# Even layer: earlier spatial-gating matmuls, new places for the gate's weights, bias and mixed tiles, reordered Scalar and Vector work

A Trainium2 kernel in raw Bass, reviewed for correctness before it was run.

## The reference

~~~python
import jax, jax.numpy as jnp
from jax import lax
import numpy as np
D_MODEL = 1024
BATCH = 1
SEQ = 256
DEPTH = 2
N_GMLP_GROUPS = 8
GMLP_GROUP_DIM = 64
GMLP_WIDTH = N_GMLP_GROUPS * GMLP_GROUP_DIM
CHUNK = 128
N_SB_HEADS = 8
SB_HEAD_DIM = 64
SB_WIDTH = N_SB_HEADS * SB_HEAD_DIM
SB_BLOCK = 128
EVEN_IN_WIDTH = 2 * GMLP_WIDTH + 3 * SB_WIDTH
EVEN_MIX_WIDTH = GMLP_WIDTH + SB_WIDTH
CONV_WIDTH = D_MODEL
CONV_K = 3
N_GROUPS = 4
EXPERTS_PER_GROUP = 8
N_EXPERTS = N_GROUPS * EXPERTS_PER_GROUP
EXPERT_TOP_K = 2
EXPERT_FF = 512
EPS = 1e-6
N_EVEN = (DEPTH + 1) // 2
N_ODD = DEPTH // 2
kernel_name = "hybrid_gmlp_stickbreak_shortconv_hmoe"
def rms_norm(x, gain):
    xf = x.astype(jnp.float32)
    y = xf * lax.rsqrt(jnp.mean(xf * xf, axis=-1, keepdims=True) + EPS)
    return (y * gain.astype(jnp.float32)).astype(x.dtype)
def chunked_spatial_gating(u, v, w_s, b_s, v_gain):
    b, s, g, d = v.shape
    v = rms_norm(v, v_gain)
    causal = jnp.tril(jnp.ones((CHUNK, CHUNK), dtype=bool))
    w = jnp.where(causal[None], w_s, jnp.zeros_like(w_s)).astype(v.dtype)
    vc = v.reshape(b, s // CHUNK, CHUNK, g, d)
    mixed = jnp.einsum('gts,bnsgd->bntgd', w, vc) + b_s.T.astype(v.dtype)[None, None, :, :, None]
    return u * mixed.reshape(b, s, g, d)
def stick_breaking_attention(q, k, v):
    b, s, h, d = q.shape
    nb = s // SB_BLOCK
    scale = d ** -0.5
    qb = q.reshape(b, nb, SB_BLOCK, h, d).transpose(1, 0, 2, 3, 4)
    kpos = jnp.arange(s)
    def block(args):
        qi, i = args
        z = jnp.einsum('bthd,bshd->bhts', qi, k).astype(jnp.float32) * scale
        qpos = i * SB_BLOCK + jnp.arange(SB_BLOCK)
        causal = kpos[None, :] < qpos[:, None]
        log_beta = jax.nn.log_sigmoid(z)
        log_keep = jnp.where(causal, jax.nn.log_sigmoid(-z), 0.0)
        suffix = lax.cumsum(log_keep, axis=3, reverse=True) - log_keep
        a = jnp.where(causal, jnp.exp(log_beta + suffix), 0.0)
        return jnp.einsum('bhts,bshd->bthd', a.astype(v.dtype), v)
    out = lax.map(block, (qb, jnp.arange(nb)))
    return out.transpose(1, 0, 2, 3, 4).reshape(b, s, h, d)
def short_conv_mixer(p, conv_w):
    gate_b, gate_c, h = jnp.split(p, 3, axis=-1)
    y = gate_c * h
    conv = lax.conv_general_dilated(
        y, conv_w.astype(y.dtype)[:, None, :],
        window_strides=(1,), padding=[(CONV_K - 1, 0)],
        dimension_numbers=('NWC', 'WIO', 'NWC'),
        feature_group_count=CONV_WIDTH)
    return gate_b * conv
def hierarchical_moe(x, w_router_group, w_router_expert, w_gate, w_up, w_down):
    b, s, d = x.shape
    t = x.reshape(-1, d)
    group_prob = jax.nn.softmax((t @ w_router_group).astype(jnp.float32), axis=-1)
    top_gp, top_g = lax.top_k(group_prob, 1)
    top_gp, top_g = top_gp[:, 0], top_g[:, 0]
    expert_logits = jnp.einsum('td,gde->tge', t, w_router_expert).astype(jnp.float32)
    sel_logits = jnp.take_along_axis(expert_logits, top_g[:, None, None], axis=1)[:, 0]
    top_el, top_e = lax.top_k(sel_logits, EXPERT_TOP_K)
    top_ep = jax.nn.softmax(top_el, axis=-1)
    expert_idx = top_g[:, None] * EXPERTS_PER_GROUP + top_e
    weights = top_gp[:, None] * top_ep
    combine = jnp.sum(jax.nn.one_hot(expert_idx, N_EXPERTS, dtype=jnp.float32) * weights[..., None], axis=1)
    combine = combine.astype(t.dtype)
    out = jnp.zeros_like(t)
    for e in range(N_EXPERTS):
        h = jax.nn.silu(t @ w_gate[e]) * (t @ w_up[e])
        out = out + combine[:, e:e + 1] * (h @ w_down[e])
    return out.reshape(b, s, d)
def setup_inputs(seed: int = 0) -> dict:
    key = jax.random.key(seed)
    ks = jax.random.split(key, 18)
    f32 = jnp.float32
    nrm = lambda k, shape, scale: jax.random.normal(k, shape, f32) * scale
    return {
        "x": jax.random.normal(ks[0], (BATCH, SEQ, D_MODEL), f32),
        "even_w_in": nrm(ks[1], (N_EVEN, D_MODEL, EVEN_IN_WIDTH), D_MODEL ** -0.5),
        "even_w_out": nrm(ks[2], (N_EVEN, EVEN_MIX_WIDTH, D_MODEL), EVEN_MIX_WIDTH ** -0.5),
        "gmlp_w_s": nrm(ks[3], (N_EVEN, N_GMLP_GROUPS, CHUNK, CHUNK), CHUNK ** -0.5),
        "gmlp_b_s": 1.0 + nrm(ks[4], (N_EVEN, N_GMLP_GROUPS, CHUNK), 0.1),
        "gmlp_v_gain": 1.0 + nrm(ks[5], (N_EVEN, N_GMLP_GROUPS, GMLP_GROUP_DIM), 0.05),
        "odd_w_in": nrm(ks[6], (N_ODD, D_MODEL, 3 * CONV_WIDTH), D_MODEL ** -0.5),
        "odd_conv_w": nrm(ks[7], (N_ODD, CONV_K, CONV_WIDTH), CONV_K ** -0.5),
        "odd_w_out": nrm(ks[8], (N_ODD, CONV_WIDTH, D_MODEL), CONV_WIDTH ** -0.5),
        "norm_mix": 1.0 + nrm(ks[9], (DEPTH, D_MODEL), 0.05),
        "norm_ffn": 1.0 + nrm(ks[10], (DEPTH, D_MODEL), 0.05),
        "router_group": nrm(ks[11], (DEPTH, D_MODEL, N_GROUPS), D_MODEL ** -0.5),
        "router_expert": nrm(ks[12], (DEPTH, N_GROUPS, D_MODEL, EXPERTS_PER_GROUP), D_MODEL ** -0.5),
        "w_gate": nrm(ks[13], (DEPTH, N_EXPERTS, D_MODEL, EXPERT_FF), D_MODEL ** -0.5),
        "w_up": nrm(ks[14], (DEPTH, N_EXPERTS, D_MODEL, EXPERT_FF), D_MODEL ** -0.5),
        "w_down": nrm(ks[15], (DEPTH, N_EXPERTS, EXPERT_FF, D_MODEL), EXPERT_FF ** -0.5),
        "norm_final": 1.0 + nrm(ks[16], (D_MODEL,), 0.05),
    }
def reference(x, even_w_in, even_w_out, gmlp_w_s, gmlp_b_s, gmlp_v_gain,
              odd_w_in, odd_conv_w, odd_w_out, norm_mix, norm_ffn,
              router_group, router_expert, w_gate, w_up, w_down, norm_final):
    b, s, _ = x.shape
    for l in range(DEPTH):
        h = rms_norm(x, norm_mix[l])
        i = l // 2
        if l % 2 == 0:
            p = h @ even_w_in[i]
            u, v, q, k, vv = jnp.split(
                p, [GMLP_WIDTH, 2 * GMLP_WIDTH, 2 * GMLP_WIDTH + SB_WIDTH,
                    2 * GMLP_WIDTH + 2 * SB_WIDTH], axis=-1)
            u = jax.nn.gelu(u, approximate=False).reshape(b, s, N_GMLP_GROUPS, GMLP_GROUP_DIM)
            v = jax.nn.gelu(v, approximate=False).reshape(b, s, N_GMLP_GROUPS, GMLP_GROUP_DIM)
            a_out = chunked_spatial_gating(u, v, gmlp_w_s[i], gmlp_b_s[i], gmlp_v_gain[i])
            heads = lambda t: t.reshape(b, s, N_SB_HEADS, SB_HEAD_DIM)
            b_out = stick_breaking_attention(heads(q), heads(k), heads(vv))
            mix = jnp.concatenate([a_out.reshape(b, s, GMLP_WIDTH),
                                   b_out.reshape(b, s, SB_WIDTH)], axis=-1) @ even_w_out[i]
        else:
            mix = short_conv_mixer(h @ odd_w_in[i], odd_conv_w[i]) @ odd_w_out[i]
        x = x + mix
        x = x + hierarchical_moe(rms_norm(x, norm_ffn[l]), router_group[l], router_expert[l],
                                 w_gate[l], w_up[l], w_down[l])
    return rms_norm(x, norm_final)
_drawn_inputs = setup_inputs
def setup_inputs(seed=0):
    import zlib
    import numpy as np
    out = dict(_drawn_inputs(seed))
    spreads = {}
    factors = {}
    for name, (base, spread) in spreads.items():
        noise = np.random.default_rng([zlib.crc32(name.encode()), seed]).standard_normal(out[name].shape)
        drawn = base * np.exp(spread * noise) if base else spread * noise
        out[name] = __import__('jax').numpy.asarray(drawn.astype(out[name].dtype))
    for name, factor in factors.items():
        out[name] = (out[name] * factor).astype(out[name].dtype)
    return out
~~~

## The kernel before

This version passed the check below.

Parts that the change does not touch are left out, as marked.

~~~python
from contextlib import ExitStack, contextmanager
import concourse.bass as bass
from concourse import mybir
F32 = mybir.dt.float32
F32R = mybir.dt.float32r
BF16 = mybir.dt.bfloat16
I32 = mybir.dt.int32
ALU = mybir.AluOpType
ACT = mybir.ActivationFunctionType
AX_X = mybir.AxisListType.X
P = 128
D = 1024
S = 256
TT = S // P
K = D // P
HK = K // 2
HD = 64
NH = 8
G = 4
EG = 8
NE = G * EG
FF = 512
CAP = 32
NP = P // CAP
FP = FF // NP
DP = D // NP
CONV = 3
RANKS = 256
EPS = 1e-6
BIG = 1e30
LINEAR = 40.0
RING = 9
LAG = 2
SLOT = 4096
TRI = 3
TURNS = NE // TRI
MAX_MORE = (S - 1) // CAP
MAX_TOTAL = 2 * S // CAP
L_EVEN = 0
EARLY = 2
RING_FIRST = (0, 1, 3)
MIDDLE = 5
PAUSE = MIDDLE * TRI - 1
SPARE_XG = 1
PER_MOE = 3 * NE - 3
L_MOE = [7, 7 + PER_MOE + 9]
L_ODD = 7 + PER_MOE
L_GAIN = L_MOE[1] + PER_MOE
HOLE = L_ODD + 8
FINE = 4 * TRI
LAST_TWO = (NE - 2, NE - 1)
ROLLED = FINE // TRI
QUARTERS = [range(2 * q, 2 * q + 2) for q in range(4)]
HALVES = [range(HK * h, HK * (h + 1)) for h in range(2)]
PIECES = [range(k, k + 1) for k in range(K)]
OPENING = PIECES[0:4] + QUARTERS[2:]
SPLIT = [L_EVEN + i for i in range(7)] + [L_ODD + i for i in range(8)]
# ... lines 58 to 65 left out
SINGLE = [z for z in SPLIT if z not in (L_EVEN, L_EVEN + 1, L_ODD)]
# ... lines 67 to 73 left out
WHOLE = [(layer, expert) for layer in range(2) for expert in range(NE) if is_whole(expert)]
# ... lines 75 to 88 left out
def trunk(nc, x_in, even_first, even_second, even_w_in, even_w_out, gmlp_w_s, gmlp_b_s, columns,
          odd_first, odd_w_in, odd_w_out, norm_gains, router, expert_weights_in, last_down, norm_final, out):
    with ExitStack() as ctx:
        def sb(name, cols, dt=F32, rows=P):
            return ctx.enter_context(nc.sbuf_tensor(name, [rows, cols], dt))
        def sem(name):
            return ctx.enter_context(nc.semaphore(name))
        def sb_halves(name, cols, pieces=1):
            with ExitStack() as first:
                halves = [first.enter_context(nc.sbuf_tensor(f"{name}_halves{i}", [P, cols // pieces], F32R))
# ... lines 99 to 107 left out
        low_hi, low_lo = scr_halves[:, 3584:4096], scr_halves[:, 3072:3584]
        vsq = scr[:, 3584:4096]
        xb = scr[:, :]
        m, m_halves = sb_halves("m", 5128)
# ... lines 112 to 114 left out
                 ((scr[:, 0:2048], scr[:, 2048:4096]), (aux[:, :], m[:, 3080:5128])))
        opening = ring[:, SLOT + SLOT // 2:3 * SLOT].rearrange("p (k c) -> p k c", k=K)
        x_raw, w_raw = opening[:, :, 0:S], opening[:, :, S:S + 512]
        xT = m[:, 0:2048].rearrange("p (k t) -> p k t", k=K)
        squares = m[:, 2056:3080]
        hT_hi = scr_halves[:, 0:2048].rearrange("p (k t) -> p k t", k=K)
        hT_lo = [w.rearrange("p (k t) -> p k t", k=K) for w in (aux_halves[:, :], scr_halves[:, 2048:4096])]
        mix_hi = [w.rearrange("p (j t) -> p j t", j=K) for w in (scr_halves[:, 0:2048], aux_halves[:, :])]
        mix_lo = [w.rearrange("p (j t) -> p j t", j=K) for w in (aux_halves[:, :], m_halves[:, 3080:5128])]
        uT_flat = m[:, 0:1024]
        uT = uT_flat.rearrange("p (j t) -> p j t", j=4)
        v = m[:, 1024:2048].rearrange("p (t c) -> p t c", t=TT)
        qT = m[:, 2048:3072].rearrange("p (j t) -> p j t", j=4)
        kT = m[:, 3072:4096].rearrange("p (j t) -> p j t", j=4)
        vv = m[:, 4096:5120].rearrange("p (t c) -> p t c", t=TT)
        ws = m[:, 2048:3072].rearrange("p (g s) -> p g s", g=NH)
        bs = m[:, 3072:3584].rearrange("p (j t) -> p j t", j=4)
        cbuf = m[:, 0:1024].rearrange("p (j t) -> p j t", j=4)
        PAD = CONV - 1
        ybuf = m[:, 1024:1024 + 4 * (S + PAD)].rearrange("p (j t) -> p j t", j=4)
        cv = m[:, 2056:3080].rearrange("p (j t) -> p j t", j=4)
        rdiag = m[:, 2560:2560 + TT * P].rearrange("p (t c) -> p t c", t=TT)
        used_m = [0]
        def temp(cols):
            at = used_m[0]
            used_m[0] += cols
            assert used_m[0] <= 3080
            return m[:, at:at + cols]
        xg = temp(TRI * K * CAP).rearrange("p (i k c) -> p i k c", i=TRI, k=K)
        last_hhT = xg[:, TRI - 1, 0:4, :].rearrange("p k c -> p (k c)")
        sel = temp(TT * TRI * CAP).rearrange("p (t c) -> p t c", t=TT)
        wsel = temp(TT * P).rearrange("p (t c) -> p t c", t=TT)
# ... lines 147 to 152 left out
        TAIL = 6
# ... lines 154 to 163 left out
        HALO = NE // 2
# ... lines 165 to 189 left out
        psum = ctx.enter_context(nc.psum_tensor("psum", [P, 8, 512], F32))
        bank = [psum[:, i, :] for i in range(8)]
        score = [psum[:, 0, :], psum[:, 1, :], psum[:, 2:4, 0:S]]
        GU, YB, XB, BB = bank[4], bank[5], bank[6], bank[7]
# ... lines 194 to 304 left out
        def _(sp):
            def load(n, src, dst):
                sp.dma_start(dst, src).then_inc(landed[place(n)], 16)
            def fill(n, src, dst):
                former = n - RING
                if is_split(former + LAG):
                    former += LAG
                if former >= 0:
                    sp.wait_ge(*used_up(former))
                load(n, src, dst)
            def piece_of(flat, ks, width):
                run = flat[P * width * ks.start:P * width * ks.stop]
                return run.rearrange("(p k f) -> p k f", p=P, f=width)
            def load_piece(n, src, part, landed_of):
                ks = pieces(n)[part]
                sp.dma_start(wide(n)[:, ks.start:ks.stop, :], piece_of(src, ks, 512)).then_inc(landed_of[part], 16)
            def load_early(l, i, part, parts):
                w = matrix(l, EARLY, i)
# ... lines 323 to 327 left out
            def load_spare(l):
                sp.wait_ge(*((y_ready, after(l - 1, EARLY)) if l else used_up(L_EVEN)))
                sp.dma_start(spare, matrix(l, EARLY, 2)).then_inc(spare_landed, 16)
            def matrix(l, e, mat):
                w = expert_weights_in[l, e][:, SLOT * mat:SLOT * (mat + 1)]
# ... lines 333 to 342 left out
            def whole(l, e, i, former):
                at = third(l, (i - 1) % TRI)
                sp.wait_ge(y_ready, after(l, former))
                sp.dma_start(ring[:, SLOT * 3 * at:SLOT * 3 * (at + 1)], expert_weights_in[l, e]).then_inc(whole_landed[at], 16)
            def turns(l, start, stop):
                with sp.Fori(start, stop) as b:
                    for i in range(TRI):
                        whole(l, b * TRI + i, i, b * TRI + (i - TRI))
            def overflow(l):
                X = xs[l]
                sp.wait_ge(extra_ready, l + 1)
                with further(sp) as each:
                    with each() as (e, r, n):
                        for mat in range(3):
                            sp.wait_ge(X[("done", "gate", "gu")[mat]], n)
                            src = matrix(l, e, mat)
                            if mat < 2:
                                dst = xb.rearrange("p (k f) -> p k f", k=K)
                            else:
                                dst = xb.rearrange("p (j d) -> p j d", j=4)
                            sp.dma_start(dst, src).then_inc(X["landed"], 16)
            def experts(l):
                if l:
                    first(l, 2, 2)
                    load_spare(l)
                first(l, 0, 0)
                first(l, 0, 1)
                if l == 0:
                    load_spare(l)
                first(l, 0, 2)
                first(l, 1, 0)
                if l == 0:
                    first(l, 1, 1)
                sp.wait_ge(*((even_lo, 6), (pb_ready, 4))[l])
                load_early(l, 0, 0, 1)
                first(l, 1, 2 - l)
                first(l, 2, 1 - l)
                load_early(l, 1, 0, 2)
                first(l, 1 + (l == 0), 2 * l)
                first(l, 2, 2 - l)
                load_early(l, 1, 1, 2)
                for e in range(EARLY + 2, FINE):
                    second(l, e)
                for i in range(TRI):
                    e = FINE + i
                    whole(l, e, i, e - TRI)
                turns(l, ROLLED + 1, MIDDLE + 1)
                overflow(l)
                turns(l, MIDDLE + 1, TURNS)
# ... lines 392 to 397 left out
                n = entry(l, NE - 1)
                sp.wait_ge(*used_up(n + 2 - RING))
                for j in range(NP):
                    sp.dma_start(tall(n + 2)[:, j, :], last_down[l, j]).then_inc(quarter_landed[j], 16)
            for i, ks in enumerate(OPENING):
                sp.dma_start(opening[:, ks.start:ks.stop, :], piece_of(even_first, ks, S + 512)).then_inc(first_landed[i], 16)
            for i in range(len(QUARTERS)):
                load_piece(L_EVEN + 1, even_second, i, quarter_landed)
                if i == 0:
                    for t in range(TT):
                        sp.dma_start(x[:, t, :], x_in[0, t * P:(t + 1) * P, :]).then_inc(x_loaded[t], 16)
            fill(L_EVEN + 2, even_w_in[4], wide(L_EVEN + 2))
            sp.dma_start(rw, router).then_inc(router_loaded, 16)
            sp.dma_start(colsT[:, :], columns).then_inc(columns_loaded, 16)
            for n, c in ((3, 1), (4, 0)):
                fill(L_EVEN + n, even_w_in[c], wide(L_EVEN + n))
# ... lines 414 to 416 left out
            for n, c in enumerate((2, 4, 0, 3, 5, 1)):
                if n == 0:
                    sp.wait_ge(*used_up(L_ODD - RING))
                    for i in range(len(QUARTERS)):
                        load_piece(L_ODD, odd_first, i, first_landed)
# ... lines 422 to 426 left out
            fill(L_GAIN, norm_final.partition_broadcast(P), slot(L_GAIN)[:, 0:D])
            sp.wait_ge(scaled, 1)
            sp.dma_start(out[0, 0:P, :], fin[:, 0, :]).then_inc(out_stored, 16)
            sp.wait_ge(out_stored, 16 * TT)
        @block.gpsimd
        def _(pool):
# ... lines 433 to 469 left out
        def _(act):
# ... lines 471 to 477 left out
            preloads = [0]
            def preload(func):
                act.activation(junk[:, preloads[0]:preloads[0] + 1], eps[:, 0:1], func)
                preloads[0] += 1
# ... lines 482 to 555 left out
            def even():
                L = L_EVEN
                def hi(i):
                    for half in range(2):
                        weight_hi(L + i, half)
# ... lines 561 to 564 left out
                act.activation(nones_r[:, :], nones[:, :], ACT.Copy)
                hi(2)
                hi(3)
                LATE = 2
                def piece(i):
                    return att[i].rearrange("p (b t) -> p b t", b=2) if i == LATE else att[i]
                def logs(g):
                    for i in (LATE, 0, 1):
                        act.wait_ge(clip_ready, 3 * g + (i + 1) % 3 + 1)
                        ins = act.activation(att[i], att[i], ACT.Exp)
                        if i != 1:
                            link(ins)
                    link(ins)
                    for i in (LATE, 0, 1):
                        act.activation(att[i], att[i], ACT.Ln, bias=1.0).then_inc(ln_ready, 1)
                    act.wait_ge(sp_ready, 3 * g + 1)
                    act.activation(low_hi, att[LATE], ACT.Copy).then_inc(low_hi_made, 1)
                def weights(g):
                    for i in (0, 1, LATE):
                        act.wait_ge(s_ready, 3 * g + i + 1)
                        act.activation(piece(i), score[i], ACT.Exp).then_inc(a_ready, 1)
                logs(0)
                hi(4)
                weights(0)
                for t in range(TT):
                    act.wait_ge(v_ready, t + 1)
                    act.activation(v[:, t, :], bank[6 + t][:, :], ACT.Gelu, scale=rstd[:, t:t + 1]).then_inc(v_gelu, 1)
                act.wait_ge(ssv_ready, 1)
                act.activation(ssv[:, :], ssv[:, :], ACT.Sqrt, bias=eps[:, 0:1], scale=1.0 / HD).then_inc(stdv_ready, 1)
                act.wait_ge(z_ready, 2)
                act.dma_start(ws, gmlp_w_s).then_inc(ws_loaded, 16)
                for a in range(2):
                    src = gmlp_b_s[0].rearrange("(j a) t -> a j t", a=2)[a]
                    act.dma_start(bs[64 * a:64 * a + 64], src.partition_broadcast(HD)).then_inc(bs_loaded, 16)
                logs(1)
                hi(5)
                def gelu_u(j):
                    act.wait_ge(u_scaled, j + 1)
                    act.activation(uT[:, 2 * j:2 * j + 2, :], uT[:, 2 * j:2 * j + 2, :], ACT.Gelu).then_inc(u_gelu, 1)
                weights(1)
                gelu_u(0)
                gelu_u(1)
                for j in range(4):
                    act.wait_ge(gate_made, j + 1)
                    act.activation(mix_hi[0][:, j, :], uT[:, j, :], ACT.Copy).then_inc(even_hi, 1)
                act.wait_ge(av_taken, 1)
                act.activation(mix_hi[0][:, 4:6, :], att_out, ACT.Copy).then_inc(even_hi, 1)
                act.wait_ge(av_ready, 2)
                act.activation(mix_hi[0][:, 6:8, :], bank[4][:, :].rearrange("p (j t) -> p j t", j=2),
                               ACT.Copy).then_inc(even_hi, 1)
                hi(6)
            def odd():
                L = L_ODD
                def hi(i):
                    for half in range(2):
                        weight_hi(L + i, half)
                def mixer_hi(s):
                    for j in range(2):
                        act.wait_ge(mix_made, 2 * s + j + 1)
                        act.activation(mix_hi[1][:, 4 * s + 2 * j:4 * s + 2 * j + 2, :], cv[:, 2 * j:2 * j + 2, :],
                                       ACT.Copy).then_inc(mix_hi_made, 1)
                hi(1)
                hi(2)
                hi(3)
                mixer_hi(0)
                hi(4)
                hi(5)
                hi(6)
                mixer_hi(1)
                hi(7)
            def expert(l, e):
                act.wait_ge(gu_ready, after(l, e))
# ... lines 637 to 666 left out
            def more_experts(l):
                X = xs[l]
# ... lines 669 to 705 left out
        def _(dve):
# ... lines 707 to 711 left out
            def update(l):
                def add(t, c, out, count):
                    dve.wait_ge(out, count)
                    xt = x[:, t, 512 * c.start:512 * c.stop].rearrange("p (c d) -> p c d", d=512)
                    dve.tensor_tensor(xt, psum[:, 2 * t + c.start:2 * t + c.stop, :], xt, ALU.add).then_inc(x_new, 1)
                add(0, slice(0, 2), o_ready, (TT + 1) * l + 1)
                invert(l, 0)
# ... lines 719 to 777 left out
            def even():
                L = L_EVEN
                def lo(i):
                    for half in range(2):
                        weight_lo(L + i, half)
# ... lines 783 to 795 left out
                LATE = 2
                def piece(i):
                    return att[i].rearrange("p (b t) -> p b t", b=2) if i == LATE else att[i]
                def clip(g):
                    dve.wait_ge(z_ready, g + 1)
                    for i in (LATE, 0, 1):
                        dve.tensor_scalar(piece(i), score[i], LINEAR, None, ALU.min).then_inc(clip_ready, 1)
                def softplus(g):
# ... lines 804 to 807 left out
                    dve.tensor_tensor(low_lo, att[LATE], low_hi.bitcast(F32), ALU.subtract).then_inc(low_lo_made, 1)
                lo(3)
                clip(0)
                softplus(0)
                for t in range(TT):
                    dve.wait_ge(vv_ready, t + 1)
                    dve.tensor_scalar(vv[:, t, :], bank[4 + t][:, :], rstd[:, t:t + 1], None, ALU.mult).then_inc(vv_taken, 1)
                lo(4)
                for t in range(TT):
                    dve.wait_ge(v_gelu, t + 1)
                    link(dve.tensor_tensor(vsq, v[:, t, :], v[:, t, :], ALU.mult))
                    ins = dve.tensor_reduce(ssv[:, NH * t:NH * (t + 1)], vsq.rearrange("p (g c) -> p g c", g=NH),
                                            AX_X, ALU.add)
                    ins.then_inc(ssv_ready, 1) if t == TT - 1 else link(ins)
                clip(1)
                dve.wait_ge(stdv_ready, 1)
                link(dve.reciprocal(rsv[:, :], ssv[:, :]))
                for t in range(TT):
                    vg = v[:, t, :].rearrange("p (g c) -> p g c", g=NH)
                    dve.tensor_tensor(vg, vg, rsv[:, NH * t:NH * (t + 1)].unsqueeze(2).to_broadcast([P, NH, HD]),
                                      ALU.mult).then_inc(vn_ready, 1)
                dve.wait_ge(av_ready, 1)
                dve.tensor_copy(att_out, bank[6][:, :].rearrange("p (j t) -> p j t", j=2)).then_inc(av_taken, 1)
                softplus(1)
                def scale_u(j):
                    dve.wait_ge(u_ready, j + 1)
                    dve.tensor_tensor(uT[:, 2 * j:2 * j + 2, :], bank[4 + j][:, :].rearrange("p (j t) -> p j t", j=2),
                                      per_token(token_scale[0]), ALU.mult).then_inc(u_scaled, 1)
                scale_u(0)
                dve.wait_ge(ws_loaded, 16)
                for j in range(2):
                    dve.tensor_tensor(ws[:, 4 * j:4 * j + 4, :], ws[:, 4 * j:4 * j + 4, :],
                                      upto[:, :].unsqueeze(1).to_broadcast([P, 4, P]), ALU.mult).then_inc(ws_ready, 1)
                lo(5)
                dve.wait_ge(bs_loaded, 32)
                dve.wait_ge(columns_loaded, 16)
                def gated(j):
                    if j % 2 == 0:
                        dve.wait_ge(gate_ready, j // 2 + 1)
                    g3 = bank[6 + j // 2][:, S * (j % 2):S * (j % 2 + 1)].rearrange("p (c t) -> p c t", c=2)
                    mixed = vsq[:, S * (j % 2):S * (j % 2 + 1)]
                    link(dve.scalar_tensor_tensor(out=mixed.rearrange("p (c t) -> p c t", c=2), in0=g3,
                                                  scalar=colsT[:, 24 + j:25 + j],
                                                  in1=bs[:, j, :].unsqueeze(1).to_broadcast([P, 2, P]),
                                                  op0=ALU.mult, op1=ALU.add))
                    dve.wait_ge(u_gelu, j // 2 + 1)
                    dve.tensor_tensor(uT[:, j, :], mixed, uT[:, j, :], ALU.mult).then_inc(gate_made, 1)
                def gated_lo(j):
                    dve.wait_ge(even_hi, j + 1)
                    dve.tensor_tensor(mix_lo[0][:, j, :], uT[:, j, :], mix_hi[0][:, j, :].bitcast(F32),
                                      ALU.subtract).then_inc(even_lo, 1)
                gated(0)
                scale_u(1)
                gated_lo(0)
                for j in range(1, 4):
                    gated(j)
                    gated_lo(j)
                dve.wait_ge(even_hi, 5)
                dve.tensor_tensor(mix_lo[0][:, 4:6, :], att_out, mix_hi[0][:, 4:6, :].bitcast(F32),
                                  ALU.subtract).then_inc(even_lo, 1)
                dve.wait_ge(even_hi, 6)
                dve.tensor_tensor(mix_lo[0][:, 6:8, :], bank[4][:, :].rearrange("p (j t) -> p j t", j=2),
                                  mix_hi[0][:, 6:8, :].bitcast(F32), ALU.subtract).then_inc(even_lo, 1)
                lo(6)
            def odd():
                L = L_ODD
                def lo(i):
                    for half in range(2):
                        weight_lo(L + i, half)
                def c_copy(s):
                    for j in range(2):
                        dve.wait_ge(pc_ready, 2 * s + j + 1)
# ... lines 880 to 907 left out
                def gate(s):
                    for j in range(2):
                        dve.wait_ge(pb_ready, 2 * s + j + 1)
                        c2 = cv[:, 2 * j:2 * j + 2, :]
                        dve.tensor_tensor(c2, bank[4 + j][:, :].rearrange("p (j t) -> p j t", j=2), c2,
# ... lines 913 to 986 left out
            def more_blocks(l):
# ... lines 988 to 1000 left out
                dve.sem_inc(extra_ready, 1)
            def at(e, t):
                return (e + t * (NE + 1))
            def turn_h(to=hhT):
# ... lines 1005 to 1067 left out
            def more_experts(l):
                X = xs[l]
# ... lines 1070 to 1109 left out
            dve.wait_ge(squared, 2)
            dve.tensor_tensor(ssq[:, :], half_ssq[:, 0:2], half_ssq[:, 2:4], ALU.add).then_inc(ssq_ready, 1)
            dve.wait_ge(std_ready, 2 * TT + 1)
            dve.reciprocal(rstd[:, :], ssq[:, :]).then_inc(final_rstd, 1)
# ... lines 1114 to 1117 left out
        def _(pe):
# ... lines 1119 to 1138 left out
            def put_x(t):
                for part in range(NP):
                    pe.matmul(bank[part][:, DP * t:DP * (t + 1)], ident[:, :], x[:, t, DP * part:DP * (part + 1)],
                              start=False, stop=False, skip_group_check=True)
            def keep_busy(times, to=bank[0]):
                for _ in range(times):
                    pe.matmul(to[:, 0:P], nones[:, :], nones[:, :], start=True, stop=True)
            PAIRS = ((0, 0), (0, 1), (1, 0))
            def halves(n, **dims):
                form = "p (k f) -> p k f" if "k" in dims else "p (j d) -> p j d"
                return [w.rearrange(form, **dims) for w in (hi_slot(n), lo_slot(n))]
            def channels(n, banks, ready, between=None):
# ... lines 1151 to 1153 left out
                def product(c, k, a, b):
                    return pe.matmul(bank[banks[c // 2]][:, (c % 2) * S:(c % 2 + 1) * S],
                                     w[a][:, k, P * c:P * (c + 1)], h[b][:, k, :],
                                     start=k == 0 and a + b == 0 and not (first and c % 2),
                                     stop=k == K - 1 and a == 1, skip_group_check=first)
                def last_product(c, k, last):
                    if c % 2 and k == K - 1:
                        last.then_inc(ready, 1)
                if not first:
                    pe.wait_ge(w_lo, split_whole(n))
                    for c in range(4):
                        for k in range(K):
                            for a, b in PAIRS:
                                last = product(c, k, a, b)
                        last_product(c, K - 1, last)
                        if between and c == 2:
                            between()
                    return
                for part, ks in enumerate(pieces(n)):
                    if n == L_EVEN:
                        pe.wait_ge(w_hi, split_count(n, part))
                        pe.wait_ge(hi_made, part + 1)
                        for (a, b), (made, count) in zip(PAIRS, ((None, 0), (lo_made, part + 1), (w_lo, split_count(n, part)))):
                            if made:
                                pe.wait_ge(made, count)
                            for c in range(4):
                                for k in ks:
                                    last = product(c, k, a, b)
                                if a:
                                    last_product(c, ks[-1], last)
                        continue
                    pe.wait_ge(w_lo, split_count(n, part))
                    if n != L_EVEN + 1:
                        pe.wait_ge(lo_made, len(PIECES) * l + part + 1)
                    for c in range(4):
# ... lines 1189 to 1191 left out
                        last_product(c, ks[-1], last)
                    if between:
                        between(part)
            def tokens(n, banks, ready, between):
                w, h = halves(n, k=K), (hT_hi, hT_lo[0])
                for t in range(TT):
                    for k in range(K):
                        if t == 0 and k % HK == 0:
                            pe.wait_ge(w_lo, split_count(n, k // HK))
                        for a, b in PAIRS:
# ... lines 1202 to 1233 left out
            def even():
                L = L_EVEN
# ... lines 1236 to 1241 left out
                def scores(h0):
# ... lines 1243 to 1252 left out
                    for keys in range(2):
                        for r in range(2):
                            n = S - P * keys
                            diagonals = bank[2 * keys + r][:, 0:2 * n].rearrange("p (b t) -> p b t", b=2)[:, :, 0:P]
                            last = pe.matmul(diagonals, ident16[:, :], diag16[:, :].unsqueeze(1).to_broadcast([P, 2, P]),
                                             start=False, stop=False, skip_group_check=True)
                    last.then_inc(z_ready, 1)
                def suffixes(g):
                    for r in range(2):
                        pe.wait_ge(sp_ready, 3 * g + r + 2)
# ... lines 1263 to 1271 left out
                    for half in (low_hi, low_lo):
                        for r in range(2):
                            last = pe.matmul(bank[2 + r][:, 0:S], nlin_r[:, :], half[:, S * r:S * (r + 1)], start=False,
                                             stop=half is low_lo, skip_group_check=True)
                    last.then_inc(s_ready, 1)
                def values(h0, b):
                    pe.wait_ge(a_ready, 3 * (h0 // 4 + 1))
                    for h in range(h0, h0 + 4, 2):
                        for keys in range(2):
                            for one in (h, h + 1):
                                lo = P * keys
                                n, i = S - lo, h % 4 // 2
                                a = att[2][:, S * (one % 2):S * (one % 2 + 1)] if keys else att[one % 2]
                                o = bank[b][HD * (one % 2):HD * (one % 2 + 1), S * (h % 4 // 2):S * (h % 4 // 2 + 1)]
                                last = pe.matmul(o[:, lo:S], vv[:, keys, HD * one:HD * (one + 1)],
                                                 a[:, n * i:n * (i + 1)], start=keys == 0,
                                                 stop=keys == 1, skip_group_check=True)
                    last.then_inc(av_ready, 1)
                def first_scores():
                    pe.wait_ge(scales_ready, 1)
                    pe.wait_ge(q_taken, 2)
                    pe.wait_ge(k_taken, 2)
                    scores(0)
                tokens(L + 2, (4, 5), vv_ready, first_scores)
                tokens(L + 3, (6, 7), v_ready, lambda: suffixes(0))
                pe.wait_ge(vv_taken, 2)
                pe.wait_ge(v_gelu, 1)
                values(0, 6)
                scores(4)
                channels(L + 4, (4, 5), u_ready, between=lambda: suffixes(1))
                pe.wait_ge(av_taken, 1)
                pe.wait_ge(v_gelu, 2)
                pe.wait_ge(ws_ready, 2)
                pe.wait_ge(vn_ready, 2)
                for j in range(4):
                    for c in range(2):
                        for g in (2 * j, 2 * j + 1):
                            last = pe.matmul(bank[6 + j // 2][HD * (g % 2):HD * (g % 2 + 1),
                                                              S * (j % 2) + P * c:S * (j % 2) + P * (c + 1)],
                                             v[:, c, HD * g:HD * (g + 1)], ws[:, g, :], start=True, stop=True)
                    if j % 2:
                        last.then_inc(gate_ready, 1)
                pe.wait_ge(u_scaled, 1)
                values(4, 4)
                project_out(L + 5, 0, lambda j: pe.wait_ge(even_lo, j + 1 if j < 4 else 4 + (j - 2) // 2))
            def odd():
                L = L_ODD
                for s in range(2):
                    if s:
                        pe.wait_ge(pc_taken, 2)
                    channels(L + 3 * s, (0, 1), pc_ready)
                    if s == 0:
                        scales(1)
                    if s:
                        pe.wait_ge(y_made, 2)
                    channels(L + 3 * s + 1, (2, 3), ph_ready)
                    if s:
                        pe.wait_ge(mix_made, 2)
                    channels(L + 3 * s + 2, (4, 5), pb_ready)
                pe.wait_ge(y_made, 4)
                project_out(L + 6, 1, lambda j: pe.wait_ge(mix_lo_made, j // 2 + 1))
            def gate_up(w_of, block_of, lo):
                for k in range(K):
                    for part in range(NP):
                        last = pe.matmul(GU[CAP * part:CAP * (part + 1), lo:lo + FP], block_of(k),
                                         w_of(k)[:, FP * part:FP * (part + 1)], start=k == 0, stop=k == K - 1)
                return last
# ... lines 1339 to 1367 left out
            def gate_and_up(l, e, wait_weights, w_of, i):
                pe.wait_ge(xg_ready, after(l, e))
                for mat, used in enumerate((gate_used, gu_ready)):
                    wait_weights(mat)
                    gate_up(w_of(mat), lambda k: xg[:, i, k, :], FP * mat).then_inc(used, 1)
            def combine(l, e):
                if not isinstance(e, int) or e:
# ... lines 1375 to 1387 left out
            def first_expert(l, e):
                n = entry(l, e)
                expert(l, e, e, lambda mat: wait_landed(pe, n + mat), lambda mat: lambda k: wide(n + mat)[:, k, :],
                       tall(n + 2))
            def early_expert(l):
                halves = [[w.rearrange("p (k f) -> p k f", k=HK) for w in early[l][mat]] for mat in range(2)]
                def wait_weights(mat):
                    if mat < 2:
                        pe.wait_ge(early_landed[mat], (32, 64)[mat] * (l + 1))
                    else:
                        pe.wait_ge(spare_landed, 16 * (l + 1))
                expert(l, EARLY, EARLY, wait_weights, lambda mat: lambda k: halves[mat][k // HK][:, k % HK, :], spare)
            def apart_expert(l, T, i):
                n = entry(l, TRI + i)
                def wait_weights(mat):
                    pe.wait_ge(landed[place(n + mat)], (T + (single_count(n + mat) - 1)) * 16)
                expert(l, T * TRI + i, i, wait_weights, lambda mat: lambda k: wide(n + mat)[:, k, :], tall(n + 2))
            def whole_expert(l, T, i):
                n = entry(l, FINE + i)
                def wait_weights(mat):
                    if mat == 0:
                        pe.wait_ge(whole_landed[place(n) // 3], (T + (whole_count(l, FINE + i) - ROLLED)) * 16)
                expert(l, T * TRI + i, i, wait_weights, lambda mat: lambda k: wide(n + mat)[:, k, :], tall(n + 2))
            def last_experts(l):
                e, f = LAST_TWO
                n, z = entry(l, e), entry(l, f)
                gate_and_up(l, e, lambda mat: wait_landed(pe, n + mat), lambda mat: lambda k: wide(n + mat)[:, k, :], e % TRI)
                combine(l, e)
                gather_next(l, e, e % TRI)
                pe.wait_ge(hhT_ready, after(l, e))
                gate_and_up(l, f, lambda mat: wait_landed(pe, z + mat), lambda mat: lambda k: wide(z + mat)[:, k, :], f % TRI)
                keep_busy(9, XB)
                wait_landed(pe, n + 2)
                down(tall(n + 2)).then_inc(y_ready, 1)
                combine(l, f)
                pe.wait_ge(hhT_ready, after(l, f))
                down(tall(z + 2), last_hhT, lambda part: pe.wait_ge(quarter_landed[part], 16 * (l + 2))).then_inc(y_ready, 1)
            def moe(l):
                pe.wait_ge(x_new, 3 * l + 1)
# ... lines 1427 to 1441 left out
                pe.matmul(ranks[:, NE:2 * NE], ones16[:, :], chosen[:, 0, :], start=True, stop=False)
                pe.matmul(ranks[:, NE:2 * NE], below16[:, :], chosen[:, 1, :], start=False, stop=True).then_inc(rank_ready, 1)
                for t in range(TT):
                    last = pe.matmul(BB[:, 0:NE], ones16[:, :], chosen[:, t, :], start=t == 0, stop=t == TT - 1)
# ... lines 1446 to 1469 left out
            def more_experts(l):
                X = xs[l]
                pe.wait_ge(extra_ready, l + 1)
                with further(pe) as each:
                    xw, xt = xb.rearrange("p (k f) -> p k f", k=K), xb.rearrange("p (j d) -> p j d", j=4)
                    scatter_result(l, PAUSE).then_inc(X["done"], 1)
                    with each() as (e, r, n):
# ... lines 1477 to 1479 left out
                        for mat in range(2):
                            pe.wait_ge(X["landed"], n * 48 - 16 * (2 - mat))
                            gate_up(lambda k: xw[:, k, :], lambda k: xg[:, SPARE_XG, k, :], FP * mat).then_inc(X[("gate", "gu")[mat]], 1)
                        turn_wsel().then_inc(X["turned"], 1)
                        pe.wait_ge(X["evac"], n)
# ... lines 1485 to 1497 left out
def kernel(**inputs):
# ... lines 1499 to 1534 left out
    for name, array in laid_out.items():
        a = np.ascontiguousarray(array)
        arrays[f"in_{name}"] = a
        args.append(nc.dram_tensor(f"in_{name}", a.shape, mybir.dt.from_np(a.dtype), kind="ExternalInput").ap())
    args.append(nc.dram_tensor("out", (1, S, D), F32, kind="ExternalOutput").ap())
# ... lines 1540 to 1542 left out
~~~

## The change

The change moves the spatial-gating matmuls of the even layer into the middle of the u projection, so that their result is ready before the second attention group finishes. The masked weights are split over the halves of qT and kT that the first score group frees. They and the bias are loaded from the sync queue as soon as `z_ready` allows. The mixed result gets a four-part buffer over `v`, so all four bias steps can run ahead of the gelu of u. The first early expert load can then start at `av_ready` 2 instead of after the last low half.

~~~diff
--- before.py
+++ after.py
@@ -126,10 +126,11 @@
         v = m[:, 1024:2048].rearrange("p (t c) -> p t c", t=TT)
         qT = m[:, 2048:3072].rearrange("p (j t) -> p j t", j=4)
         kT = m[:, 3072:4096].rearrange("p (j t) -> p j t", j=4)
         vv = m[:, 4096:5120].rearrange("p (t c) -> p t c", t=TT)
-        ws = m[:, 2048:3072].rearrange("p (g s) -> p g s", g=NH)
-        bs = m[:, 3072:3584].rearrange("p (j t) -> p j t", j=4)
+        ws = [m[:, at:at + 512].rearrange("p (g s) -> p g s", g=4) for at in (2048, 3072)]
+        bs = m[:, 2560:3072].rearrange("p (j t) -> p j t", j=4)
+        mixed = m[:, 1024:2048].rearrange("p (j t) -> p j t", j=4)
         cbuf = m[:, 0:1024].rearrange("p (j t) -> p j t", j=4)
         PAD = CONV - 1
         ybuf = m[:, 1024:1024 + 4 * (S + PAD)].rearrange("p (j t) -> p j t", j=4)
         cv = m[:, 2056:3080].rearrange("p (j t) -> p j t", j=4)
@@ -360,21 +361,32 @@
                                 dst = xb.rearrange("p (k f) -> p k f", k=K)
                             else:
                                 dst = xb.rearrange("p (j d) -> p j d", j=4)
                             sp.dma_start(dst, src).then_inc(X["landed"], 16)
+            def load_gate_mix():
+                sp.wait_ge(z_ready, 1)
+                for half in range(2):
+                    sp.dma_start(ws[half], gmlp_w_s[:, 4 * half:4 * half + 4, :]).then_inc(ws_loaded, 16)
+            def load_gate_bias():
+                sp.wait_ge(z_ready, 2)
+                for a in range(2):
+                    src = gmlp_b_s[0].rearrange("(j a) t -> a j t", a=2)[a]
+                    sp.dma_start(bs[64 * a:64 * a + 64], src.partition_broadcast(HD)).then_inc(bs_loaded, 16)
             def experts(l):
                 if l:
                     first(l, 2, 2)
                     load_spare(l)
                 first(l, 0, 0)
                 first(l, 0, 1)
                 if l == 0:
+                    load_gate_mix()
                     load_spare(l)
                 first(l, 0, 2)
                 first(l, 1, 0)
                 if l == 0:
+                    load_gate_bias()
                     first(l, 1, 1)
-                sp.wait_ge(*((even_lo, 6), (pb_ready, 4))[l])
+                sp.wait_ge(*((av_ready, 2), (pb_ready, 4))[l])
                 load_early(l, 0, 0, 1)
                 first(l, 1, 2 - l)
                 first(l, 2, 1 - l)
                 load_early(l, 1, 0, 2)
@@ -590,24 +602,25 @@
                     act.wait_ge(v_ready, t + 1)
                     act.activation(v[:, t, :], bank[6 + t][:, :], ACT.Gelu, scale=rstd[:, t:t + 1]).then_inc(v_gelu, 1)
                 act.wait_ge(ssv_ready, 1)
                 act.activation(ssv[:, :], ssv[:, :], ACT.Sqrt, bias=eps[:, 0:1], scale=1.0 / HD).then_inc(stdv_ready, 1)
-                act.wait_ge(z_ready, 2)
-                act.dma_start(ws, gmlp_w_s).then_inc(ws_loaded, 16)
-                for a in range(2):
-                    src = gmlp_b_s[0].rearrange("(j a) t -> a j t", a=2)[a]
-                    act.dma_start(bs[64 * a:64 * a + 64], src.partition_broadcast(HD)).then_inc(bs_loaded, 16)
+                preload(ACT.Exp)
                 logs(1)
-                hi(5)
                 def gelu_u(j):
                     act.wait_ge(u_scaled, j + 1)
                     act.activation(uT[:, 2 * j:2 * j + 2, :], uT[:, 2 * j:2 * j + 2, :], ACT.Gelu).then_inc(u_gelu, 1)
-                weights(1)
-                gelu_u(0)
-                gelu_u(1)
-                for j in range(4):
+                def gated_hi(j):
                     act.wait_ge(gate_made, j + 1)
                     act.activation(mix_hi[0][:, j, :], uT[:, j, :], ACT.Copy).then_inc(even_hi, 1)
+                gelu_u(0)
+                hi(5)
+                preload(ACT.Exp)
+                weights(1)
+                gated_hi(0)
+                gated_hi(1)
+                gelu_u(1)
+                gated_hi(2)
+                gated_hi(3)
                 act.wait_ge(av_taken, 1)
                 act.activation(mix_hi[0][:, 4:6, :], att_out, ACT.Copy).then_inc(even_hi, 1)
                 act.wait_ge(av_ready, 2)
                 act.activation(mix_hi[0][:, 6:8, :], bank[4][:, :].rearrange("p (j t) -> p j t", j=2),
@@ -827,42 +840,47 @@
                     dve.tensor_tensor(vg, vg, rsv[:, NH * t:NH * (t + 1)].unsqueeze(2).to_broadcast([P, NH, HD]),
                                       ALU.mult).then_inc(vn_ready, 1)
                 dve.wait_ge(av_ready, 1)
                 dve.tensor_copy(att_out, bank[6][:, :].rearrange("p (j t) -> p j t", j=2)).then_inc(av_taken, 1)
+                dve.wait_ge(ws_loaded, 32)
+                for half in range(2):
+                    dve.tensor_tensor(ws[half], ws[half], upto[:, :].unsqueeze(1).to_broadcast([P, 4, P]),
+                                      ALU.mult).then_inc(ws_ready, 1)
                 softplus(1)
                 def scale_u(j):
                     dve.wait_ge(u_ready, j + 1)
                     dve.tensor_tensor(uT[:, 2 * j:2 * j + 2, :], bank[4 + j][:, :].rearrange("p (j t) -> p j t", j=2),
                                       per_token(token_scale[0]), ALU.mult).then_inc(u_scaled, 1)
-                scale_u(0)
-                dve.wait_ge(ws_loaded, 16)
-                for j in range(2):
-                    dve.tensor_tensor(ws[:, 4 * j:4 * j + 4, :], ws[:, 4 * j:4 * j + 4, :],
-                                      upto[:, :].unsqueeze(1).to_broadcast([P, 4, P]), ALU.mult).then_inc(ws_ready, 1)
-                lo(5)
-                dve.wait_ge(bs_loaded, 32)
-                dve.wait_ge(columns_loaded, 16)
+                def mix_out(j):
+                    dve.wait_ge(gate_ready, j // 2 + 1)
+                    g3 = bank[6 + j // 2][:, S * (j % 2):S * (j % 2 + 1)].rearrange("p (c t) -> p c t", c=2)
+                    return dve.scalar_tensor_tensor(out=mixed[:, j, :].rearrange("p (c t) -> p c t", c=2), in0=g3,
+                                                    scalar=colsT[:, 24 + j:25 + j],
+                                                    in1=bs[:, j, :].unsqueeze(1).to_broadcast([P, 2, P]),
+                                                    op0=ALU.mult, op1=ALU.add)
                 def gated(j):
-                    if j % 2 == 0:
-                        dve.wait_ge(gate_ready, j // 2 + 1)
-                    g3 = bank[6 + j // 2][:, S * (j % 2):S * (j % 2 + 1)].rearrange("p (c t) -> p c t", c=2)
-                    mixed = vsq[:, S * (j % 2):S * (j % 2 + 1)]
-                    link(dve.scalar_tensor_tensor(out=mixed.rearrange("p (c t) -> p c t", c=2), in0=g3,
-                                                  scalar=colsT[:, 24 + j:25 + j],
-                                                  in1=bs[:, j, :].unsqueeze(1).to_broadcast([P, 2, P]),
-                                                  op0=ALU.mult, op1=ALU.add))
                     dve.wait_ge(u_gelu, j // 2 + 1)
-                    dve.tensor_tensor(uT[:, j, :], mixed, uT[:, j, :], ALU.mult).then_inc(gate_made, 1)
+                    dve.tensor_tensor(uT[:, j, :], mixed[:, j, :], uT[:, j, :], ALU.mult).then_inc(gate_made, 1)
                 def gated_lo(j):
                     dve.wait_ge(even_hi, j + 1)
                     dve.tensor_tensor(mix_lo[0][:, j, :], uT[:, j, :], mix_hi[0][:, j, :].bitcast(F32),
                                       ALU.subtract).then_inc(even_lo, 1)
+                scale_u(0)
+                dve.wait_ge(bs_loaded, 32)
+                dve.wait_ge(columns_loaded, 16)
+                for j in range(4):
+                    last = mix_out(j)
+                link(last)
                 gated(0)
+                gated(1)
+                lo(5)
                 scale_u(1)
                 gated_lo(0)
-                for j in range(1, 4):
-                    gated(j)
-                    gated_lo(j)
+                gated_lo(1)
+                gated(2)
+                gated_lo(2)
+                gated(3)
+                gated_lo(3)
                 dve.wait_ge(even_hi, 5)
                 dve.tensor_tensor(mix_lo[0][:, 4:6, :], att_out, mix_hi[0][:, 4:6, :].bitcast(F32),
                                   ALU.subtract).then_inc(even_lo, 1)
                 dve.wait_ge(even_hi, 6)
@@ -1165,10 +1183,10 @@
                         for k in range(K):
                             for a, b in PAIRS:
                                 last = product(c, k, a, b)
                         last_product(c, K - 1, last)
-                        if between and c == 2:
-                            between()
+                        if between:
+                            between(c)
                     return
                 for part, ks in enumerate(pieces(n)):
                     if n == L_EVEN:
                         pe.wait_ge(w_hi, split_count(n, part))
@@ -1297,21 +1315,27 @@
                 pe.wait_ge(vv_taken, 2)
                 pe.wait_ge(v_gelu, 1)
                 values(0, 6)
                 scores(4)
-                channels(L + 4, (4, 5), u_ready, between=lambda: suffixes(1))
-                pe.wait_ge(av_taken, 1)
-                pe.wait_ge(v_gelu, 2)
-                pe.wait_ge(ws_ready, 2)
-                pe.wait_ge(vn_ready, 2)
-                for j in range(4):
-                    for c in range(2):
-                        for g in (2 * j, 2 * j + 1):
-                            last = pe.matmul(bank[6 + j // 2][HD * (g % 2):HD * (g % 2 + 1),
-                                                              S * (j % 2) + P * c:S * (j % 2) + P * (c + 1)],
-                                             v[:, c, HD * g:HD * (g + 1)], ws[:, g, :], start=True, stop=True)
-                    if j % 2:
-                        last.then_inc(gate_ready, 1)
+                def gate_mix():
+                    pe.wait_ge(av_taken, 1)
+                    pe.wait_ge(v_gelu, 2)
+                    pe.wait_ge(ws_ready, 2)
+                    pe.wait_ge(vn_ready, 2)
+                    for j in range(4):
+                        for c in range(2):
+                            for g in (2 * j, 2 * j + 1):
+                                last = pe.matmul(bank[6 + j // 2][HD * (g % 2):HD * (g % 2 + 1),
+                                                                  S * (j % 2) + P * c:S * (j % 2) + P * (c + 1)],
+                                                 v[:, c, HD * g:HD * (g + 1)], ws[g // 4][:, g % 4, :], start=True, stop=True)
+                        if j % 2:
+                            last.then_inc(gate_ready, 1)
+                def after_block(c):
+                    if c == 1:
+                        gate_mix()
+                    elif c == 2:
+                        suffixes(1)
+                channels(L + 4, (4, 5), u_ready, between=after_block)
                 pe.wait_ge(u_scaled, 1)
                 values(4, 4)
                 project_out(L + 5, 0, lambda j: pe.wait_ge(even_lo, j + 1 if j < 4 else 4 + (j - 2) // 2))
             def odd():
~~~

## The check

The check is the build for the chip, then a run in the instruction-level simulator with its race detector on. The run must end, and the outputs must be finite and agree with the reference within bounds. The ways it can end:

A. it passes
B. a data race: two accesses to the same memory (SBUF, PSUM or DRAM) that nothing orders, a PSUM bank conflict among them
C. a semaphore race: a wait that different increments can meet, or an increment or clear that is not ordered with a wait and can change what the wait sees
D. deadlock or hang: instructions wait on each other for ever, whether the build finds the cycle, the simulator stops, or the run times out
E. NaN or inf turns up in an output or on the way
F. wrong values: finite, but they differ from the reference by more than the check allows
G. a read of memory that was never written or still holds another tile's data, or an access out of bounds
H. the build refuses the kernel: no space, an operand or instruction that the hardware rules do not allow, or a check of the builder such as low-precision accumulation
I. the chip stops the program with an error

## The review, before the run

**Least trusted: `mixed` over `v`.**
- `mixed = m[:, 1024:2048]` with j=4 gives `mixed[:, j, :]` columns 1024+256j to 1280+256j.
- `v` occupies the same columns with t=2, so `v[:, 0, :]` is 1024:1536 and `v[:, 1, :]` is 1536:2048.
- `gate_mix` reads `v[:, c, HD * g:HD * (g + 1)]` for both chunks c, with g = 2j and 2j+1. It raises `gate_ready` after j=1 and after j=3.
- `mix_out(0)` writes 1024:1280, which is chunk 0, groups 0–3. Only j=0,1 read it, so `gate_ready` 1 covers it.
- `mix_out(1)` writes 1280:1536, which is chunk 0, groups 4–7. PE reads these at j=2 and j=3, after the first increment.
- `mix_out(1)` waits only for `j // 2 + 1` = 1. DVE's earlier wait in `scale_u(0)` is `u_ready` 1, raised before `gate_mix` starts. The `bs_loaded` wait traces back to `z_ready` 2, also earlier.
- No visible wait orders this Vector write after the eight remaining matmuls. It is a write against an unordered read.
- `mix_out(2)` and `mix_out(3)` wait for `gate_ready` 2 and are safe.
- The old code wrote `mixed` into `vsq`, so it had no such overlap.

**Second doubtful place: `gated_hi(0)` and `gated_hi(1)`.**
- They write `mix_hi[0][:, 0:2, :]`, which is `scr_halves[:, 0:512]`. `hT_hi` occupies `scr_halves[:, 0:2048]`.
- `channels(L + 4, ...)` still reads `hT_hi` for c=3, after `suffixes(1)` has run at c=2.
- ACT reaches these copies after `weights(1)` (`s_ready` 6, raised before c=3) and `gate_made` 1 and 2.
- `gated(0)` and `gated(1)` now precede `scale_u(1)`, so `gate_made` no longer implies `u_ready` 2.
- Formerly both `gelu_u` calls came first, so `u_scaled` 2 proved that the projection had ended. That proof is gone for j=0,1.
- `hi(5)` belongs to the next weight matrix. By the ring's lag, its high slot depends on entry 3, not on this projection.
- `gated_lo` stays after `scale_u(1)`, so `mix_lo[0]` over `hT_lo[0]` is safe.

**Weights and bias.**
- `ws` takes 2048:2560 and 3072:3584, the q and k columns of heads 0–3. `z_ready` 1 follows `scores(0)`, which read them.
- `bs` takes 2560:3072, the q columns of heads 4–7, and waits for `z_ready` 2.
- Two DMAs of 16 meet `ws_loaded` 32, and two more meet `bs_loaded` 32.
- Two Vector multiplies meet `ws_ready` 2. The index `ws[g // 4][:, g % 4, :]` matches the split load.

**PSUM.**
- `gate_mix` uses banks 6 and 7 after `av_taken` 1 and `v_gelu` 2, while the projection uses 4 and 5.
- `mix_out(0)` and `mix_out(1)` read bank 6 while PE writes bank 7. That is safe.
- `values(4, 4)` still waits for `u_scaled` 1 before it reuses bank 4.

**Deadlock.**
- `gate_mix` needs `ws_ready` 2 and `vn_ready` 2. DVE reaches both after `clip(1)` and `av_ready` 1, which PE has already produced.
- `softplus(1)` comes later on DVE, and PE needs it only at c=2.
- `gelu_u(0)` waits for `u_scaled` 1, and `scale_u(0)` itself waits only for `u_ready` 1; the `softplus(1)` ahead of it on DVE needs `logs(1)`, which ACT runs before `gelu_u(0)`. `gelu_u(1)` comes after `gated_hi(1)`, and DVE does not need it until `gated(2)`.
- The sync queue's new waits need nothing loaded behind them. No cycle found.

**Early expert load.** `av_ready` 2 follows PE's reads of `vv`, `att` and `ws`. The layer-0 destinations are not shown, so this is only plausible.

**Same-engine order.** Only the last `mix_out` is linked. It covers the earlier ones if Vector completes in order.

**Build and numerics.** The shapes agree and the arithmetic is unchanged. Two extra `preload` calls need spare `junk` columns, whose width is not shown.

The simulated timing may happen to give right values, but the race detector looks for missing order, and two places lack it.

A 4%, B 89%, C 1%, D 1%, E 0%, F 2%, G 1%, H 2%, I 0%.

Forecast: B.

## The result

The version failed with a data race.

~~~text
RaceCondition: Single-core race (core 0)
WRITE(m) without proper synchronization with prior op READ(m) which is PE instruction #398, but this WRITE is only synchronized with PE instructions through #397.
Prior Instruction I-2934 :  PE Matmult out=[dt.float32@psum_set+3584:[[4096, 64], [1, 128]]] in=[dt.float32@m_set+3072:[[5128, 128], [1, 128]], dt.float32@m_set+1280:[[5128, 128], [1, 64]]] start_tensor_calc=True stop_tensor_calc=True tile_size=(128, 64) tile_position=(0, 0) 
Current Instruction I-1326 : DVE TensorScalarPtr wait:S[gate_ready]>=1 out=[dt.float32@m_set+1280:[[5128, 128], [1, 256]]] in=[dt.float32@psum_set+3328:[[4096, 128], [1, 256]], dt.float32@colsT_set+25:[[28, 128], [1, 1]], dt.float32@m_set+2688:[[5128, 128], [0, 2], [1, 128]]] op0=AluOpType.mult reverse0=False op1=AluOpType.add reverse1=False apply_transpose=False is_tensor_scalar_addr=False is_scalar_tensor_tensor=True is_tensor_tensor_scan=False negate_second_output=False 
~~~

## The repair

A later version passed the same check. Against the failing version:

~~~diff
--- before.py
+++ after.py
@@ -609,18 +609,19 @@
                     act.wait_ge(u_scaled, j + 1)
                     act.activation(uT[:, 2 * j:2 * j + 2, :], uT[:, 2 * j:2 * j + 2, :], ACT.Gelu).then_inc(u_gelu, 1)
                 def gated_hi(j):
                     act.wait_ge(gate_made, j + 1)
                     act.activation(mix_hi[0][:, j, :], uT[:, j, :], ACT.Copy).then_inc(even_hi, 1)
                 gelu_u(0)
                 hi(5)
                 preload(ACT.Exp)
                 weights(1)
+                act.wait_ge(u_ready, 2)
                 gated_hi(0)
                 gated_hi(1)
                 gelu_u(1)
                 gated_hi(2)
                 gated_hi(3)
                 act.wait_ge(av_taken, 1)
                 act.activation(mix_hi[0][:, 4:6, :], att_out, ACT.Copy).then_inc(even_hi, 1)
                 act.wait_ge(av_ready, 2)
                 act.activation(mix_hi[0][:, 6:8, :], bank[4][:, :].rearrange("p (j t) -> p j t", j=2),
@@ -845,19 +846,19 @@
                 for half in range(2):
                     dve.tensor_tensor(ws[half], ws[half], upto[:, :].unsqueeze(1).to_broadcast([P, 4, P]),
                                       ALU.mult).then_inc(ws_ready, 1)
                 softplus(1)
                 def scale_u(j):
                     dve.wait_ge(u_ready, j + 1)
                     dve.tensor_tensor(uT[:, 2 * j:2 * j + 2, :], bank[4 + j][:, :].rearrange("p (j t) -> p j t", j=2),
                                       per_token(token_scale[0]), ALU.mult).then_inc(u_scaled, 1)
                 def mix_out(j):
-                    dve.wait_ge(gate_ready, j // 2 + 1)
+                    dve.wait_ge(gate_ready, 2)
                     g3 = bank[6 + j // 2][:, S * (j % 2):S * (j % 2 + 1)].rearrange("p (c t) -> p c t", c=2)
                     return dve.scalar_tensor_tensor(out=mixed[:, j, :].rearrange("p (c t) -> p c t", c=2), in0=g3,
                                                     scalar=colsT[:, 24 + j:25 + j],
                                                     in1=bs[:, j, :].unsqueeze(1).to_broadcast([P, 2, P]),
                                                     op0=ALU.mult, op1=ALU.add)
                 def gated(j):
                     dve.wait_ge(u_gelu, j // 2 + 1)
                     dve.tensor_tensor(uT[:, j, :], mixed[:, j, :], uT[:, j, :], ALU.mult).then_inc(gate_made, 1)
                 def gated_lo(j):
~~~

## Which parts matter

Each of these was run through the same check:

- only the part of the repair at lines 618 to 618 (from `gated_hi(0)`) of the failing version: failed with a data race, as before
- only the part of the repair at lines 854 to 854 (from `dve.wait_ge(gate_ready, j // 2 + 1)`) of the failing version: failed with a data race ("RaceCondition: Single-core race (core 0) / WRITE(scr_halves0) without proper synchronization with prior op READ(scr_halves0) which is PE instruction #442, but this WRITE is only synchronized with PE instructions through #439. / Prior Instruction I-2981 :  PE Matmult out=[dt.float32@psum_set+2816:[[4096, 128], [1, 256]]] in=[dt.float32r@scr_halves0_set:[[4096, 128], [1, 256]], dt.float32r@ring_halves6_set+384:[[4096, 128], [1, 128]]] start_tensor_calc=False stop_tensor_calc=False tile_size=(128, 128) tile_position=(0, 0) ")

## Why

**The fault.** The change gives the gate's mixed result a new place, `mixed = m[:, 1024:2048]`, which is exactly the memory of `v`. It also lets `mix_out(1)` write there while TensorE still reads `v`.

`gate_mix` raises `gate_ready` twice: after j=1 and after j=3. The wait `dve.wait_ge(gate_ready, j // 2 + 1)` asks for 1 at j=0 and j=1. That wait follows the PSUM bank that is read (`bank[6 + j // 2]`), not the columns of `v` that are overwritten.

The message decodes as follows.
- Vector writes `m_set+1280`, 256 columns. That is `mixed[:, 1, :]` (1024 + 256).
- It reads PSUM at 3328 = 6·512 + 256, so bank 6, j=1. `colsT_set+25` is `24 + j`, and `m_set+2688` is 2560 + 128, the bias of j=1.
- The matmul writes 3584 = 7·512, the start of bank 7, partitions from 0. That is j=2, c=0, g=4.
- Its operand `m_set+3072` is `ws[1][:, 0, :]`, and `m_set+1280` is `v[:, 0, 256:320]`.

It is the first matmul after the increment at the end of j=1. Hence the write is ordered through #397 and not after #398. Four of the eight later matmuls read columns 1280 to 1536: those with c=0 and g=4 to 7. Before the change the mixed result went into `vsq`, outside `v`.

**A second race stood behind it.** `gated_hi(0)` writes `mix_hi[0][:, 0, :]`, columns 0 to 256 of `scr_halves`, where `hT_hi` has k=0. The u projection's block c=3 still reads it.

Before the change both `gelu_u` calls came first. `gelu_u(1)` waits for `u_scaled` 2, which `scale_u(1)` raises after `u_ready` 2, so the projection was over. `gate_ready` 1, and through it `gate_made` 1, implied the same, because the gate's matmuls were issued after the whole of `channels(L + 4, ...)`. The change put `gated_hi(0)` and `gated_hi(1)` before `gelu_u(1)` and the gate's matmuls inside the projection, and both implied orders were lost.

The run with only the Vector part of the repair shows this. The matmul writes 2816 = 5·512 + 256 with weight column 384, so it is c=3. It reads `scr_halves0` from column 0, so k=0. The order ends at #439, which fits the last matmul of `suffixes(1)`. #440 to #442 would then be the three products of c=3, k=0. The writing instruction is not printed, so `gated_hi(0)` is inferred from the columns.

**The repair.** `dve.wait_ge(gate_ready, 2)` makes every `mix_out` wait for the end of `gate_mix`, and so for every read of `v`. j=0 did not need it. `act.wait_ge(u_ready, 2)` puts the first two high halves after the last product of c=3.

Both are cures, since each adds the missing order between writer and reader. Both are needed. With only the Scalar part the check failed as before; with only the Vector part it reported the second race; together they pass.

The split `ws`, the loads moved to the sync queue, the extra `preload` calls and the early load at `av_ready` 2 are unchanged in the passing version and are not part of the fault. The hook in `channels` is unchanged too, but running `gate_mix` from it, inside the projection, is what took away the order that `gate_ready` used to give the Scalar copies.

**Not settled.** No run shows whether any value came out wrong in the failing version. A narrower Vector repair, waiting for 2 only from j=1 on, is not run.

## On a chip

It could do harm: the Trainium skill's big-picture page says that the engines run in parallel and that unsynchronised access to the same memory is a real hazard. If Vector reached `mix_out(1)` before the last c=0 matmuls had read `v`, those of groups 4 to 7 of chunk 0 not yet read would be mixed from overwritten data; likewise an early Scalar copy would spoil the `hT_hi` that block c=3 still reads. This rests on that page and the code; no timing or chip run is shown.

## The review in hindsight

The forecast was right, and the deciding step was to lay `mixed` over `v` column by column: "`mix_out(1)` writes 1280:1536, which is chunk 0, groups 4–7. PE reads these at j=2 and j=3, after the first increment." That is the pair of instructions the tool printed.

The second doubtful place was right as well. The review saw that neither `gate_made` nor the reordered `gelu_u` calls prove any longer that the projection has ended, and the run with half the repair reported a race there.

One small inexactness: it gave as the reason that `gated(0)` and `gated(1)` "now precede `scale_u(1)`", but `gated(0)` did so before the change as well; what had ordered `gate_made` 1 was `gate_ready`, raised after the projection until `gate_mix` moved inside it. This changes nothing in the conclusion.

## What to carry to other kernels

When a buffer is moved onto memory that another engine still reads, list the columns of each write and find the last reader of those columns. A wait that covers the data being read, here a PSUM bank, need not cover the memory being written.

When steps on one engine are reordered, ask which waits they used to inherit from the steps that came before them. Here `gelu_u(1)` had ordered the copies after the projection without saying so. Ask the same of a semaphore whose producer moves: `gate_ready` had implied the end of the projection too, until its matmuls moved inside it.

Each failing run here printed one race, so one repaired race does not clear the rest of the change.
